# A change to a kernel

A Trainium2 kernel in raw Bass. Each change is traced through the code before it is run; then its result is given, and at the end why.

## The inputs

From the reference program:

~~~python
D_MODEL = 2048
BATCH = 1
SEQ = 256
DEPTH = 1
HEAD_DIM = 128
N_HEADS_DSA = 8
N_HEADS_MOBA = 8
KV_LATENT = 256
IDX_HEADS = 16
IDX_DIM = 64
DSA_TOPK_MAX = 256
MOBA_BLOCK = 256
MOBA_TOPK_MAX = 3
N_MEM = 256
N_HEADS_MEM = 4
D_FF = -(-8 * D_MODEL // (3 * 256)) * 256
ATTN_Q_BLOCK = 128
MOBA_Q_BLOCK = 64
DSA_WIDTH = N_HEADS_DSA * HEAD_DIM
MOBA_WIDTH = N_HEADS_MOBA * HEAD_DIM
MEM_WIDTH = N_HEADS_MEM * HEAD_DIM
SPLIT_SIZES = (DSA_WIDTH, KV_LATENT, IDX_HEADS * IDX_DIM, IDX_DIM, IDX_HEADS,
               MOBA_WIDTH, MOBA_WIDTH, MOBA_WIDTH, D_MODEL, D_MODEL)
IN_WIDTH = sum(SPLIT_SIZES)
ALPHA = (2.0 * DEPTH) ** 0.25
BETA = (8.0 * DEPTH) ** -0.25
LN_EPS = 1e-5
D_MIX = D_MODEL
D_FOURIER = D_MIX // 2
N_FOURIER_GROUPS = 4
FOURIER_GROUP = D_FOURIER // N_FOURIER_GROUPS
D_MLSTM = D_MIX - D_FOURIER
N_MLSTM_HEADS = 4
HEAD_V = D_MLSTM // N_MLSTM_HEADS
HEAD_QK = HEAD_V // 2
D_QK = N_MLSTM_HEADS * HEAD_QK
N_GATES = 4 * N_MLSTM_HEADS
CHUNK = 64
def setup_inputs(seed=0):
    out = dict(first_inputs(seed))
    for name, value in second_inputs(seed + 1).items():
        if name != "x":
            out[name + "_2"] = value
    return out
def setup_inputs(seed=0):
    import zlib
    import numpy as np
    out = dict(_drawn_inputs(seed))
    spreads = {}
    factors = {'b_gate': 8.0,
     'kv_norm_g': 8.0,
     'idx_k_norm_g': 8.0,
     'idx_k_norm_b': 8.0,
     'norm1_w_2': 8.0,
     'mlstm_norm_w_2': 28.144,
     'norm2_w_2': 8.0,
     'b_conv_2': 8.0,
     'norm_f_w_2': 7.681}
    for name, (base, spread) in spreads.items():
        noise = np.random.default_rng([zlib.crc32(name.encode()), seed]).standard_normal(out[name].shape)
        drawn = base * np.exp(spread * noise) if base else spread * noise
        out[name] = __import__('jax').numpy.asarray(drawn.astype(out[name].dtype))
    for name, factor in factors.items():
        out[name] = (out[name] * factor).astype(out[name].dtype)
    return out
~~~

## The kernel

This version passes the check below. Parts that the changes do not touch are left out, as marked.

~~~python
from contextlib import ExitStack
import numpy as np
import concourse.bass as bass
from concourse import mybir
F32 = mybir.dt.float32
F32R = mybir.dt.float32r
BF16 = mybir.dt.bfloat16
I32 = mybir.dt.int32
ALU = mybir.AluOpType
ACT = mybir.ActivationFunctionType
AX_X = mybir.AxisListType.X
P = 128
S = 256
T = S // P
D = 2048
KT = D // P
HD = 128
HEADS = 8
HEADS_MEM = 4
LATENT = 256
IDX_HEADS = 16
IDX_DIM = 64
TOPK = min(256, S // 4)
FF = 5632
FT = FF // P
FC = FF // 512
LH = 4
DV = 256
ADA = 6 * D // P
ALPHA = 2.0 ** 0.25
LN_EPS = 1e-5
# ... lines 32 to 40 stand in the diff
    first = S * kt + skew(n, kt)
    return x[:, first:first + S]
def blocks_of(x, n, b):
    first, step = 2 * b * S + skew(n, 2 * b), S + skew(n, 2 * b + 1) - skew(n, 2 * b)
    return x[:, first:first + 2 * step].rearrange("p (k t) -> p k t", k=2)[:, :, 0:S]
TILES = [("latent", 3), ("q_idx", 8), ("v_moba", 8), ("w_uk", 1), ("w_uv", 1),
         ("qk", 24), ("gate_a", 16), ("gates", 32), ("out1", 16), ("k_mem", 4), ("q_mem", 4), ("v_mem", 4), ("o_mem", 4), ("up1", 8 * FC), ("down1", FT),
         ("lstm_q", 4), ("lstm_gates", 1), ("lstm_k", 4), ("lstm_v", 8), ("lstm_o", 8), ("fourier", 8), ("out2", 16),
         ("up2", 8 * FC), ("down2", FT)]
CHUNKS = [("latent", 1), ("q_idx", 2), ("v_moba", 2), ("w_uk", 2), ("w_uv", 2),
          ("qk", 6), ("gate_a", 4), ("gates", 12), ("k_mem", 1), ("q_mem", 1), ("v_mem", 1), ("up1", 2 * FC), ("lstm_q", 1), ("lstm_gates", 1), ("lstm_k", 1),
          ("lstm_v", 2), ("lstm_o", 2), ("fourier", 2), ("up2", 2 * FC)]
WIDE = [("out1", 16), ("o_mem", 4), ("down1", FT), ("out2", 16), ("down2", FT)]
COLS = [("b_gate", 2 * KT), ("b_ada", ADA), ("norm1", KT), ("norm2", KT), ("norm_m", 8), ("w_conv", 3 * 2 * FT),
# ... lines 55 to 62 left out
CH, _ = starts(CHUNKS)
SRC, _ = starts(WIDE)
# ... lines 65 to 71 left out
        self.eng, self.sem, self.n, self.i, self.per = eng, sem, 0, None, 0
# ... lines 73 to 82 left out
def at(first, i=None, per=0):
    return first if i is None else i * per + first
def two_blocks(nc, x, xt, memt, stream, w_ada, cols, ln_cols, rows, ln_g, ln_b, norm_f, c_row, gate_bias, dft, out, max_store, gate_store):
    with ExitStack() as ctx:
        def sem(name):
            return ctx.enter_context(nc.semaphore(name))
        place = [16512]
        def sb(name, shape, dt=F32, offset=None):
            here = place[0] if offset is None else offset
            if offset is None:
                size = int(np.prod(shape[1:])) * (2 if dt == BF16 else 4)
                place[0] += -(-size // 32) * 32
            return nc.alloc_sbuf_tensor_at(name, shape, dt, offset=here)
        raw = [sb(f"raw{s}", [P, D]) for s in range(4)]
        whi = sb("whi", [P, 4, 1024], F32R)
# ... lines 98 to 107 stand in the diff
        scale_col = sb("scale_col", [P, KT])
        small = sb("small", [P, 128])
        at_pool = place[0] + SHIFT + (at_shi - place[0]) % 1024
        at_pool2 = at_pool + 49152
        shi = sb("shi", [P, 4, S], F32R, at_shi)
        slo = sb("slo", [P, 4, S], F32R, at_shi + 4096)
        gate_row = sb("gate_row", [P, D], F32, at_xhi + 8192)
        gamma_mem = sb("gamma_mem", [P, D], F32, at_xhi)
# ... lines 116 to 128 stand in the diff
        kw = sb("kw", [P, T, IDX_DIM + IDX_HEADS], F32, at_pool + 2048)
        kn = sb("kn", [P, T, 2 * IDX_DIM], F32, at_pool + 3072)
        kc = sb("kc", [P, T, IDX_DIM], F32, at_pool + 4096)
        ksq = sb("ksq", [P, T, IDX_DIM], F32, at_pool + 4608)
        qi = sb("qi", [P, 8, S], F32, at_res)
        idx_r = sb("idx_r", [P, 2, 512], F32, at_res + 8192)
        score = sb("score", [P, T, S], F32, at_res + 12288)
        best8 = sb("best8", [P, T, 8], F32, at_res + 14336)
        wi = sb("wi", [P, T, IDX_HEADS], F32, at_res + 14400)
        kiT = sb("kiT", [P, S], F32, at_res + 14592)
        qs = sb("qs", [P, 2, S], F32, at_res)
        vs = sb("vs", [P, 2, T, HD], F32, at_res + 2048)
        att_ab = sb("att_ab", [P, 2, 384], F32, at_res + 4096)
# ... lines 142 to 144 left out
        sig = sb("sig", [P, 2, 1024], F32, at_res)
        gated_a = sb("gated_a", [P, 1024], F32, at_res + 8192)
        gated_b = sb("gated_b", [P, 1024], F32, at_res + 12288)
        more_hi = {name: sb(f"more_hi_{name}", [P, 4, 1024], F32R, at - SHIFT) for name, at in
                   (("o_mem", at_pool), ("down1", at_pool2 + 16384), ("out2", at_pool2 + 1024), ("down2", at_pool2))}
        more_lo = sb("more_lo", [P, 4, 1024], F32R, at_pool + 16384 - SHIFT)
        place[0] = at_pool2
        kmT = sb("kmT", [P, HEADS_MEM, S])
        vm = sb("vm", [P, T, HEADS_MEM * HD])
        cb = sb("cb", [P, D])
        ada = [sb(f"ada{s}", [P, D]) for s in range(2)]
        gate_a = sb("gate_a", [P, KT, S], F32, place[0] - 2 * 4 * D)
        at_end = place[0]
# ... lines 158 to 164 stand in the diff
        gate_tiles = sb("gate_tiles", [KT, 2, P], F32, place[0])
        row = sb("row", [P, LATENT + 2 * IDX_DIM])
        mod = sb("mod", [P, ADA])
        expo = sb("expo", [P, 4])
# ... lines 169 to 176 stand in the diff
        hid = sb("hid", [P, FT, S], F32, at_pool - SHIFT)
        dhi = sb("dhi", [P, 4, S], F32R, at_pool + 45056 - SHIFT)
        dlo = [sb("dlo1", [P, 4, S], F32R, at_pool2 + 4096 - SHIFT), sb("dlo2", [P, 4, S], F32R, at_pool2 + 28672 + 1024 - SHIFT)]
        silu = sb("silu", [P, 1024], F32, at_pool2 - SHIFT)
        conv = sb("conv", [P, 2, 1024], F32, at_pool2 + 4096)
        gates_in_rows = [gate_row, sb("gate_row2", [P, D], F32, at_pool2 + 20480)]
        xn = sb("xn", [P, T, D], F32, at_pool)
        modulated = sb("modulated", [P, 2, 512], F32, at_pool + 16384)
        so = sb("so", [P, 8, S], F32, at_pool + 16384)
        lq = sb("lq", [P, LH, S], F32, at_pool + 24576)
        lk = sb("lk", [P, LH, S], F32, at_pool + 28672)
        mixT = sb("mixT", [P, KT, S], F32, at_pool + 32768)
        uf = sb("uf", [P, T, 1024], F32, at_pool2)
# ... lines 190 to 212 left out
        ps = ctx.enter_context(nc.psum_tensor("ps", [P, 8, 512], F32))
# ... lines 214 to 245 left out
        hi_ready = sem("hi_ready")
        lo_ready = sem("lo_ready")
        weights_used = sem("weights_used")
        pair_read = [sem(f"pair_read{p}") for p in range(2)]
        x_landed = sem("x_landed")
        xT_landed = [sem(f"xT_landed{q}") for q in range(4)]
        mem_landed = sem("mem_landed")
        mhi_ready = sem("mhi_ready")
        mlo_ready = sem("mlo_ready")
        consts_landed = sem("consts_landed")
        late_landed = sem("late_landed")
        cb_landed = sem("cb_landed")
        cb_ready = sem("cb_ready")
        ln_landed = sem("ln_landed")
# ... lines 260 to 266 stand in the diff
        shi_ready = sem("shi_ready")
        slo_ready = sem("slo_ready")
        var_ready = sem("var_ready")
        rstd_ready = sem("rstd_ready")
        mean_ready = sem("mean_ready")
        sq_ready = sem("sq_ready")
        ln_cols_landed = sem("ln_cols_landed")
        bank_done = sem("bank_done")
        added = sem("added")
        gated_ready = sem("gated_ready")
        shift_ready = sem("shift_ready")
        edge_sq = sem("edge_sq")
        edge_var = sem("edge_var")
        edge_root = sem("edge_root")
# ... lines 281 to 368 left out
        def _(sp):
# ... lines 370 to 381 left out
            for g in range(G // 4 * 4, G):
                sp.wait_ge(lo_ready, 2 * (g - 4) + 2)
                sp.dma_start(raw[g % 4][:], stream[g]).then_inc(raw_landed[g % 4], 16)
            def write(t, k):
                sp.dma_start(out[t * P:(t + 1) * P, cut(k)], xn[:, t, cut(k)]).then_inc(out_landed, 16)
            for k in range(4):
                sp.wait_ge(out_ready, k + 1)
                write(0, k)
            for k in range(2):
                sp.wait_ge(out_ready, 4 + k + 1)
                write(1, k)
                sp.wait_ge(act_out_ready, k + 1)
                write(1, 2 + k)
# ... lines 395 to 401 stand in the diff
            pool.memset(causal[:], 0.0).then_inc(built, 1)
            pool.wait_ge(built, 4)
            pool.affine_select(out=ident[:], in_=ident[:], compare_op=ALU.not_equal, fill=1.0, base=0,
                               pattern=[[-1, P]], channel_multiplier=1).then_inc(built, 1)
            for q0, c0, c1 in ((0, 0, 128), (128, 128, 384)):
                pool.affine_select(out=causal[:, c0:c1], in_=causal[:, c0:c1], compare_op=ALU.is_ge, fill=OUT_OF_SIGHT,
                                   base=q0, pattern=[[-1, c1 - c0]], channel_multiplier=1).then_inc(built, 1)
                pool.iota(iota_i[:, c0:c1], pattern=[[1, c1 - c0]], base=-q0, channel_multiplier=-1).then_inc(built, 1)
            pool.wait_ge(built, 9)
            pool.tensor_copy(dist[:], iota_i[:]).then_inc(built, 1)
            def power(n, w):
                pool.wait_ge(var_ready, n + 1)
                pool.tensor_tensor(rstd(n, 0, w), var(n, 0, w), expo[:, 0:w], ALU.pow).then_inc(rstd_ready, 1)
# ... lines 415 to 432 left out
            for t in range(T):
                for k in range(4):
                    ada_turns(first + 2 + 2 * (up_turns + 4 * t + k), 1, 2)
                    pool.tensor_tensor(res[:, t, cut(k)], res[:, t, cut(k)], gamma_mem[:, cut(k)], ALU.mult).then_inc(mem_scaled, 1)
                    pool.wait_ge(mem_scaled, 4 * t + k + 1)
                    pool.tensor_tensor(res[:, t, cut(k)], res[:, t, cut(k)], beta_mem[:, cut(k)], ALU.add).then_inc(mem_rows_ready, 1)
            ada_turns(first + 2 + 2 * (up_turns + 8), (ADA - first - 2) // 2 - up_turns - 8, 2)
            pool.wait_ge(ada_used, ADA)
            pool.wait_ge(weights_used, through(AT["lstm_q"] - 1))
# ... lines 442 to 471 left out
        def _(act):
# ... lines 473 to 491 left out
            def x_first_upper(b):
                if b % 2 == 0:
                    act.wait_ge(xT_landed[b // 2], 16)
                act.activation(blocks_of(xhi, 1, b), xT[:, 2 * b:2 * b + 2], ACT.Copy).then_inc(xhi_ready, 1)
            def x_upper(n, b0=0, b1=8, bank=0):
                for b in range(b0, b1):
                    act.wait_ge(xT_done, 8 * (n - 2) + b + 1)
                    act.activation(blocks_of(xhi, n, b), ps[:, bank + b].rearrange("p (k t) -> p k t", k=2), ACT.Copy)\
                       .then_inc(xhi_ready, 1)
            def x_upper_scaled(n, b, scale, shift):
# ... lines 502 to 512 left out
                act.activation(blocks_of(xhi, n, b), modulated[:, b % 2].rearrange("p (k t) -> p k t", k=2), ACT.Copy)\
                   .then_inc(xhi_ready, 1)
            def edge_square(e, t, k):
# ... lines 516 to 518 left out
                act.activation(ps[:, 4 * t + k], res[:, t, cut(k)], ACT.Square, bias=shift_of(t) if e < 2 else 0.0,
                               accum_out=square_sums(t, k, 1)).then_inc(edge_sq, 1)
# ... lines 521 to 523 left out
            def normed_squares(t):
                for k in range(4):
                    act.wait_ge(normed[t], k + 1)
                    act.activation(ps[:, 4 * t + k], res[:, t, cut(k)], ACT.Square, accum_out=square_sums(t, k, 1))\
                       .then_inc(edge_sq, 1)
            def centred_rows():
                act.wait_ge(offset_ready, 1)
                for k in range(4):
                    act.activation(res[:, 0, cut(k)], res[:, 0, cut(k)], ACT.Identity, bias=offset_of(0), scale=scale_of(0))\
                       .then_inc(chunk_ready[0], 1)
            def scaled_rows(count):
                act.wait_ge(scale_ready, count)
                for k in range(4):
                    act.activation(xn[:, 0, cut(k)], res[:, 0, cut(k)], ACT.Copy, scale=scale_of(0)).then_inc(chunk_ready[0], 1)
            def root(t, count):
                act.wait_ge(edge_var, count)
# ... lines 540 to 546 left out
            def first_chunk(n, g, scale, shift):
                x_upper_scaled(n, 0, scale, shift)
                x_upper_scaled(n, 1, scale, shift)
                upper(g, halves=(1,))
                upper(g + 1)
                for b in range(2, 8):
                    x_upper_scaled(n, b, scale, shift)
                    upper(g + (b + 2) // 2, halves=(b % 2,))
# ... lines 555 to 585 left out
            act.activation(ckhi[:].rearrange("p c t -> p (c t)"), ps[:, 4], ACT.Copy).then_inc(ckhi_ready, 1)
# ... lines 587 to 609 left out
            for n in range(2):
                read_out(CH["w_uk"] + n, g, tiles4(qk, 24 + 4 * n), half=n + 1)
# ... lines 612 to 615 left out
            g0 = AT["qk"]
            with act.Fori(0, 3) as i:
                for s in range(8):
                    upper(g0 + s + 1, i, 8)
                    if s % 4 == 3:
                        read_out(CH["qk"] + s // 4, g0 + s, qk[:, bass.ds(at(s - 3, i, 8), 4)].rearrange("p k t -> p (k t)"),
                                 i=i, per=8)
            g0, c0 = AT["gate_a"], CH["gate_a"]
            for head in range(HEADS):
                g, q = g0 + 2 * head, head % 4
                for j in range(2):
                    act.activation(qs[:, j], qk[:, 8 * j + head], ACT.Copy).then_inc(qv_ready, 1)
# ... lines 628 to 643 left out
            def gate(n, src, c, i):
# ... lines 645 to 647 left out
                for m in range(4):
                    ins = act.activation(sig[:, n, S * m:S * m + S], src(m), ACT.Sigmoid,
                                         bias=col[:, bass.ds(at(COL["b_gate"] + KT * n + u + m, i, 8), 1)])
# ... lines 651 to 668 left out
            def first_turn(src, hi=shi):
                for s in range(4):
                    act.activation(hi[:, s], src[:, s], ACT.Copy).then_inc(shi_ready, 1)
            def later_turns(name, src, n0, turns, hi=shi):
                g0 = AT[name] + 4 * n0
                def turn(i):
                    for s in range(4):
                        act.activation(hi[:, s], src[:, at(4 * n0 + s, i, 4)], ACT.Copy).then_inc(shi_ready, 1)
# ... lines 677 to 691 left out
            def last_turn(name, src, n0, hi=shi):
                for s in range(4):
                    act.activation(hi[:, s], src[:, 4 * n0 + s], ACT.Copy).then_inc(shi_ready, 1)
# ... lines 695 to 700 left out
            def squares(src, counts, centred, rows=(0, 1), dst=None):
                for t in rows:
                    act.wait_ge(mean_ready if centred else res_ready, counts[t])
                    bias = misc(2 + t) if centred else 0.0
                    act.activation(ps[:, 4 * t:4 * t + 4].rearrange("p b n -> p (b n)") if dst is None else dst[:], src[:, t],
# ... lines 706 to 714 left out
            def mem_upper(part):
                act.wait_ge(mem_landed, 16 * part + 16)
                for q in range(2):
                    k = 8 * part + 4 * q
                    act.activation(mhi[:, k:k + 4], mem_part[:, 4 * q:4 * q + 4], ACT.Copy).then_inc(mhi_ready, 1)
# ... lines 720 to 724 left out
            act.dma_start(res[:], x.rearrange("(t p) d -> p t d", p=P)).then_inc(x_landed, 16)
# ... lines 726 to 731 left out
            squares(res, (1, 2), True, (0,), gate_row)
            g0 = AT["k_mem"]
            upper(g0 + 1)
            squares(res, (1, 2), True, (1,))
# ... lines 736 to 771 left out
            g0, c0 = AT["up1"], CH["up1"]
# ... lines 773 to 778 left out
            first_chunk(3, g0, ln_col, ln_col[:, KT:2 * KT])
# ... lines 780 to 803 left out
            g0 = AT["lstm_q"]
# ... lines 805 to 816 left out
            first_chunk(4, g0, scale_col, mod)
            read_out(CH["lstm_q"], g0 + 3, tiles4(lq, 0))
# ... lines 819 to 888 left out
            g0, c0 = AT["up2"], CH["up2"]
# ... lines 890 to 895 left out
            first_chunk(5, g0, scale_col, mod[:, 3 * KT:4 * KT])
# ... lines 897 to 943 left out
            for k in range(2, 4):
                act.activation(xn[:, 1, cut(k)], xn[:, 1, cut(k)], ACT.Copy, scale=scale_of(1)).then_inc(act_out_ready, 1)
        @block.vector
        def _(dve):
# ... lines 948 to 956 left out
            def x_first_rest(b):
                dve.wait_ge(xhi_ready, b + 1)
                dve.tensor_tensor(blocks_of(xlo, 1, b), xT[:, 2 * b:2 * b + 2], blocks_of(xhi, 1, b).bitcast(F32), ALU.subtract)\
                   .then_inc(xlo_ready, 1)
            def x_rest(n, b0, b1, bank):
                for b in range(b0, b1):
                    dve.wait_ge(xhi_ready, 8 * (n - 1) + b + 1)
                    dve.tensor_tensor(blocks_of(xlo, n, b), ps[:, bank + b].rearrange("p (k t) -> p k t", k=2),
                                      blocks_of(xhi, n, b).bitcast(F32), ALU.subtract)\
# ... lines 966 to 975 left out
            def x_rest_scaled(n, b):
                dve.wait_ge(xhi_ready, 8 * (n - 1) + b + 1)
                dve.tensor_tensor(blocks_of(xlo, n, b), modulated[:, b % 2].rearrange("p (k t) -> p k t", k=2),
                                  blocks_of(xhi, n, b).bitcast(F32), ALU.subtract).then_inc(xlo_ready, 1)
            def first_chunk(n, g, scale, shift):
                x_odd_scaled(n, 1, scale, shift)
                x_rest_scaled(n, 0)
                x_rest_scaled(n, 1)
                rest(g, halves=(1,))
                rest(g + 1, halves=(0,))
                for b in range(2, 8):
                    if b % 2 == 1:
                        x_odd_scaled(n, b, scale, shift)
                    x_rest_scaled(n, b)
                    rest(g + (b + 1) // 2, halves=((b + 1) % 2,))
                rest(g + 4, halves=(1,))
# ... lines 992 to 1045 left out
            dve.tensor_tensor(cklo[:].rearrange("p c t -> p (c t)"), ps[:, 4], ckhi[:].rearrange("p c t -> p (c t)").bitcast(F32),
# ... lines 1047 to 1074 left out
            def best_rounds(n):
                for _ in range(n):
                    order.wait()
                    for t, (work, _, _) in enumerate(seen):
                        order.mark(dve.max(best8[:, t], work))
                    order.wait()
                    for t, (work, _, _) in enumerate(seen):
                        order.mark(dve.match_replace(work, best8[:, t], work, TAKEN))
            g0 = AT["qk"]
# ... lines 1084 to 1103 left out
            c = CH["qk"] + 4
            dve.wait_ge(pair_read[c % 2], reads(c))
            g0 = AT["gate_a"]
            with dve.Fori(0, 2) as i:
                order.enter(i, 24)
                for q in range(4):
# ... lines 1110 to 1132 left out
                    for j in range(2):
                        dve.wait_ge(att_o, at(2 * q + j + 1, i, 8))
                        dve.tensor_scalar(ohi[:, at(8 * j + q, i, 4)], ps[:, 4 + j, 0:S], 1.0, None, ALU.mult).then_inc(att_ohi, 1)
                    for j in range(2):
                        dve.wait_ge(att_ohi, at(2 * q + j + 1, i, 8))
                        dve.tensor_tensor(olo[:, at(8 * j + q, i, 4)], ps[:, 4 + j, 0:S],
                                          ohi[:, at(8 * j + q, i, 4)].bitcast(F32), ALU.subtract).then_inc(att_free, 1)
                order.leave(2)
            def first_turn(name, src, hi=shi, lo=slo):
                for s in range(4):
                    dve.wait_ge(shi_ready, SRC[name] + s + 1)
                    dve.tensor_tensor(lo[:, s], src[:, s], hi[:, s].bitcast(F32), ALU.subtract).then_inc(slo_ready, 1)
# ... lines 1145 to 1149 left out
            def later_turns(name, src, n0, turns, ada0=None, hi=shi, lo=slo):
                g0, k0 = AT[name] + 4 * n0, SRC[name] + 4 * n0
                def turn(i):
                    for s in range(4):
                        dve.wait_ge(shi_ready, at(k0 + s + 1, i, 4))
                        dve.tensor_tensor(lo[:, s], src[:, at(4 * n0 + s, i, 4)], hi[:, s].bitcast(F32), ALU.subtract)\
# ... lines 1156 to 1171 left out
            def last_turn(name, src, n0, hi=shi, lo=slo):
                for s in range(4):
                    dve.wait_ge(shi_ready, SRC[name] + 4 * n0 + s + 1)
                    dve.tensor_tensor(lo[:, s], src[:, 4 * n0 + s], hi[:, s].bitcast(F32), ALU.subtract).then_inc(slo_ready, 1)
# ... lines 1176 to 1196 left out
            def add_rows(g):
                for t in range(T):
# ... lines 1199 to 1202 left out
                    order.mark(dve.scalar_tensor_tensor(out=res[:, t], in0=res[:, t], scalar=ALPHA,
# ... lines 1204 to 1207 left out
            def norm_rows(job, beside):
                dve.wait_ge(ln_landed, 32)
                for t in range(T):
                    dve.wait_ge(sq_ready, t + 1)
                    dve.tensor_scalar(var(job + t), misc(4 + t), 1.0 / D, LN_EPS, ALU.mult, ALU.add).then_inc(var_ready, 1)
                    order.mark(dve.scalar_tensor_tensor(out=res[:, t], in0=res[:, t], scalar=misc(2 + t), in1=gamma[:],
# ... lines 1214 to 1217 left out
                    for d0, d1 in ((0, D),) if t == 0 else ((0, D // 2), (D // 2, D)):
                        dve.scalar_tensor_tensor(out=res[:, t, d0:d1], in0=res[:, t, d0:d1], scalar=rstd(job + t),
# ... lines 1220 to 1225 left out
            def add_bank(e, t, k, g):
                bank_ready(e, t, k, g)
                dve.scalar_tensor_tensor(out=res[:, t, cut(k)], in0=res[:, t, cut(k)], scalar=ALPHA, in1=ps[:, 4 * t + k],
# ... lines 1229 to 1249 left out
            def centred_variance(t, squared):
                dve.wait_ge(edge_sq, squared - 1)
# ... lines 1252 to 1256 left out
                dve.wait_ge(edge_sq, squared)
                dve.scalar_tensor_tensor(out=spread(t), in0=square_sums(t, 3, 1), scalar=1.0 / D, in1=scratch(t, 3), op0=ALU.mult,
                                         op1=ALU.subtract).then_inc(edge_var, 1)
            def mean_square(t, squared):
                dve.wait_ge(edge_sq, squared - 1)
# ... lines 1262 to 1265 left out
                dve.wait_ge(edge_sq, squared)
                dve.scalar_tensor_tensor(out=spread(t), in0=square_sums(t, 3, 1), scalar=1.0 / D, in1=scratch(t, 3), op0=ALU.mult,
                                         op1=ALU.add).then_inc(edge_var, 1)
            def scale_from_root(t, count):
                dve.wait_ge(edge_root, count)
# ... lines 1271 to 1278 left out
                dve.wait_ge(scale_ready, count)
            def offset_from_scale(t):
                dve.tensor_tensor(offset_of(t), minus_mean(t), scale_of(t), ALU.mult).then_inc(offset_ready, 1)
            def gated(e, t, k, g, gate_row):
                bank_ready(e, t, k, g)
                dve.tensor_tensor(xn[:, t, cut(k)], ps[:, 4 * t + k], gate_row[:, cut(k)], ALU.mult).then_inc(gated_ready, 1)
            def add_gated(e, t, k):
                dve.wait_ge(gated_ready, 8 * (e - 2) + 4 * t + k + 1)
                dve.tensor_tensor(res[:, t, cut(k)], res[:, t, cut(k)], xn[:, t, cut(k)], ALU.add).then_inc(added, 1)
# ... lines 1288 to 1296 left out
            def scales(first, norm):
                dve.scalar_tensor_tensor(out=scale_col[:], in0=mod[:, first:first + KT], scalar=1.0,
                                         in1=col[:, COL[norm]:COL[norm] + KT], op0=ALU.add, op1=ALU.mult).then_inc(mod_ready, 1)
            def mem_rest(part):
                for q in range(2):
                    k = 8 * part + 4 * q
                    dve.wait_ge(mhi_ready, 2 * part + q + 1)
                    dve.tensor_tensor(mlo[:, k:k + 4], mem_part[:, 4 * q:4 * q + 4], mhi[:, k:k + 4].bitcast(F32), ALU.subtract)\
# ... lines 1305 to 1348 left out
            g0, c0, n0 = AT["up1"], CH["up1"], 4 * ADA_OUT + 4
            def centre(k):
                dve.tensor_scalar(res[:, 1, cut(k)], res[:, 1, cut(k)], minus_mean(1), scale_of(1), ALU.add, ALU.mult)\
# ... lines 1352 to 1370 left out
            first_chunk(3, g0, ln_col, ln_col[:, KT:2 * KT])
# ... lines 1372 to 1397 left out
            scales(KT, "norm1")
            g0 = AT["lstm_q"]
            dve.wait_ge(mem_rows_ready, 8)
            dve.wait_ge(ln_landed, 96)
            def scaled_rows():
                for k in range(4):
                    dve.tensor_scalar(xn[:, 1, cut(k)], res[:, 1, cut(k)], scale_of(1), None, ALU.mult).then_inc(chunk_ready[1], 1)
            def widen(t, k, squared):
                dve.wait_ge(edge_sq, squared)
                order.mark(dve.scalar_tensor_tensor(out=res[:, t, cut(k)], in0=res[:, t, cut(k)], scalar=minus_mean(t),
                                                    in1=gamma[:, cut(k)], op0=ALU.add, op1=ALU.mult))
            def normalise(t):
                order.wait()
                for k in range(4):
                    dve.scalar_tensor_tensor(out=res[:, t, cut(k)], in0=res[:, t, cut(k)], scalar=scale_of(t), in1=beta[:, cut(k)],
# ... lines 1413 to 1441 left out
            first_chunk(4, g0, scale_col, mod)
# ... lines 1443 to 1536 left out
            def mirrored(h):
# ... lines 1538 to 1541 left out
                for first, cos0, sin0, count in ((1, 0, half - 1, half), (2, half + 1, 0, half - 1)):
                    cos, sin = cosines[:, :, cos0:cos0 + count], sines[:, :, sin0:sin0 + count]
# ... lines 1544 to 1546 left out
            for n in range(4):
                g = AT["lstm_o"] + 4 * n
                rest(g + 1)
                if n == 0:
                    dve.wait_ge(g_cols_T, 1)
                    dve.tensor_copy(lcols[:].rearrange("p a n -> p (a n)"), ps[:, 6, 0:32]).then_inc(g_cols, 1)
                    dve.tensor_copy(gate_tiles[:], ps[0:KT, 6, P:3 * P].rearrange("p (n q) -> p n q", n=2)).then_inc(gate_tiles_ready, 1)
# ... lines 1554 to 1587 left out
            scales(4 * KT, "norm2")
            last_turn("out2", mixT, 3)
            dve.wait_ge(gate_landed[0], 16)
            g0, c0 = AT["up2"], CH["up2"]
# ... lines 1592 to 1603 left out
            first_chunk(5, g0, scale_col, mod[:, 3 * KT:4 * KT])
            dve.memset(misc(40), 0.0).then_inc(conv_done, 1)
            def side_taps(q, side, i):
# ... lines 1607 to 1610 left out
                bank = pair(c0 + q)
                to, fro = (1, 0) if side == 0 else (0, 1)
                for m in range(4):
                    tap = at(COL["w_conv"] + 4 * FT * side + FT * q + m, i, 4)
                    ins = dve.scalar_tensor_tensor(
                        out=conv[:, q, S * m + to:S * m + to + S - 1], in0=bank[:, S * m + fro:S * m + fro + S - 1],
# ... lines 1617 to 1650 left out
            first_gated(3, G - 1, gates_in_rows[1])
            mean_square(0, 36)
            scale_from_root(0, 9)
            for k in range(4):
                dve.scalar_tensor_tensor(out=xn[:, 0, cut(k)], in0=res[:, 0, cut(k)], scalar=scale_of(0), in1=gamma[:, cut(k)],
                                         op0=ALU.mult, op1=ALU.mult).then_inc(out_ready, 1)
            for k in range(4):
                second_gated(3, k, G - 1, gates_in_rows[1])
                dve.wait_ge(added, 8 * 3 + 4 + k + 1)
                dve.tensor_tensor(xn[:, 1, cut(k)], res[:, 1, cut(k)], gamma[:, cut(k)], ALU.mult).then_inc(weighted, 1)
            mean_square(1, 40)
            scale_from_root(1, 10)
            for k in range(2):
# ... lines 1664 to 1672 stand in the diff
                if b >= 4:
                    pe.wait_ge(xlo_ready, 8 * (n - 1) + b - 3)
                for f in range(2):
                    k = 2 * b + f
# ... lines 1677 to 1691 stand in the diff
            def blocks_in(hi, lo):
                return (lambda kt: hi[:, kt]), (lambda kt: lo[:, kt])
            def bank_pair(c, i=None, per=0):
                if c >= 2:
                    pe.wait_ge(pair_read[c % 2], at(c // 2, i, per))
            def product(g, half, c, form, left, k0, ks, width, first, last, i=None, per=0, fresh=None):
                h = 2 * g + half
                if fresh is not None:
                    pe.wait_ge(xlo_ready, 8 * (fresh - 1) + (k0 + ks + 1) // 2)
                pe.wait_ge(lo_ready, at(h + 1, i, 2 * per))
                hi, lo = (w[:, h % 4, 0:ks * width].rearrange("p (k n) -> p k n", k=ks) for w in (whi, wlo))
                lhi, llo = left
                for k in range(ks):
                    kt = k0 + k
                    begins, ends = first and k == 0, last and k == ks - 1
                    for m in range(width // P if form == "T" else T):
                        for n, (w, a) in enumerate(((hi, lhi), (hi, llo), (lo, lhi))):
                            if form == "T":
                                o = ps[:, 2 * (c % 2) + m // 2, S * (m % 2):S * (m % 2) + S]
                                ins = pe.matmul(o, w[:, k, P * m:P * m + P], a(kt), start=begins and n == 0 and m % 2 == 0,
                                                stop=ends and n == 2, skip_group_check=True)
                            else:
                                o = ps[:, 2 * (c % 2) + m, 0:width]
                                ins = pe.matmul(o, a(kt)[:, P * m:P * m + P], w[:, k, :], start=begins and n == 0,
                                                stop=ends and n == 2, skip_group_check=True)
# ... lines 1717 to 1725 left out
            def wide_tile(g, k, s, i=None, left=(shi, slo), first=False, reads_of=(), rows_first=False):
# ... lines 1727 to 1735 left out
                for n_step, (half, t) in enumerate(steps):
# ... lines 1737 to 1745 left out
                    for a, w in ((hi, whi), (hi, wlo), (lo, whi)):
                        for n in range(2):
                            ins = pe.matmul(ps[:, 4 * t + 2 * half + n], a[:, s, P * t:P * t + P],
                                            w[:, h % 4, 512 * n:512 * n + 512], start=first and a is hi and w is whi, stop=False,
                                            skip_group_check=True)
# ... lines 1751 to 1756 left out
            def first_two(g, k, left, reads_of):
                hi, lo = left
                steps = [(1, 0, 0), (1, 1, 0), (1, 0, 1), (0, 1, 0), (0, 0, 0), (1, 1, 1), (0, 0, 1), (0, 1, 1)]
                for n_step, (t, half, s) in enumerate(steps):
# ... lines 1761 to 1767 left out
                    for m, (a, w) in enumerate(((hi, whi), (hi, wlo), (lo, whi))):
                        for n in range(2):
                            ins = pe.matmul(ps[:, 4 * t + 2 * half + n], a[:, s, P * t:P * t + P],
                                            w[:, h % 4, 512 * n:512 * n + 512], start=s == 0 and m == 0, stop=False,
                                            skip_group_check=True)
# ... lines 1773 to 1776 left out
            def last_four(name, g, k, left):
# ... lines 1778 to 1785 left out
                def step(t, s, n, a, w, m):
                    return pe.matmul(ps[:, 4 * t + n], a[:, s, P * t:P * t + P], w[:, 512 * (n % 2):512 * (n % 2) + 512],
                                     start=begins and s == 0 and m == 0, stop=s == 3 and m == 2, skip_group_check=True)
# ... lines 1789 to 1808 left out
                        if n == 3 or (n == 1 and s < 3):
                            ins.then_inc(weights_used, 1)
                        elif s == 3:
                            ins.then_inc(bank_done, 1)
            def wide(name, turns, left=(shi, slo), reads_of=(), rows_first=False):
                g0, k0 = AT[name], SRC[name]
                if turns > 1:
                    if name == "down2":
                        first_two(g0, k0, left, reads_of)
                    for s in range(2 if name == "down2" else 0, 4):
                        wide_tile(g0 + s, k0 + s, s, None, left, s == 0, reads_of, s == 0 and rows_first)
                    with pe.Fori(0, turns - 1 if name == "out1" else turns - 2) as i:
                        for s in range(4):
# ... lines 1822 to 1829 stand in the diff
                        n == 5, fresh=1)
            g, c = AT["q_idx"], CH["q_idx"]
            bank_pair(c)
            for s in range(4):
                for half in range(2):
                    product(g + s, half, c, "T", tokens(1), 4 * s + 2 * half, 2, 512, s == 0 and half == 0, s == 3 and half == 1)
                if s == 2:
                    pe.wait_ge(built, 5)
                    pe.wait_ge(ck_ready, 2)
                    for k in range(2):
                        for t in range(T):
                            ins = pe.transpose(ps[:, 4, S * k + P * t:S * k + P * t + P], ckv[:, t, P * k:P * k + P], ident[:])
                    ins.then_inc(small_T, 1)
# ... lines 1843 to 1850 left out
            for s in range(8):
# ... lines 1852 to 1856 left out
                for t in range(T):
                    for h in (2 * s, 2 * s + 1):
                        r0 = IDX_DIM * (h % 2)
                        ins = pe.matmul(ps[:, 4 + h % 4, S * t:S * t + S], qi[r0:r0 + IDX_DIM, s, P * t:P * t + P],
                                        kiT[r0:r0 + IDX_DIM, :], start=True, stop=True, skip_group_check=True)
# ... lines 1862 to 1866 left out
            for name, form in (("w_uk", "T"), ("w_uv", "N")):
                for half in range(2):
                    bank_pair(CH[name] + half)
                    product(AT[name], half, CH[name] + half, form, blocks_in(ckhi, cklo), 0, 2, 512, True, True)
            with pe.Fori(0, 3) as i:
                for q in range(2):
                    chunk(AT["qk"] + 4 * q, CH["qk"] + q, "T", tokens(1), i=i, per=8, chunks=1)
            pe.wait_ge(idx_relu, IDX_HEADS)
            g0, c0 = AT["gate_a"], CH["gate_a"]
            with pe.Fori(0, 2) as i:
                for q in range(4):
# ... lines 1878 to 1880 left out
                    for n in range(4):
                        product(g0 + 2 * q + n // 2, n % 2, c, "T", tokens(1), 8 * (q % 2) + 2 * n, 2, 512, q % 2 == 0 and n == 0,
                                q % 2 == 1 and n == 3, i, 8)
                        if n == 0:
                            pe.wait_ge(qv_ready, at(4 * q + 4, i, 16))
                            pe.wait_ge(att_free, at(2 * q + 1, i, 8))
                            for j, k0 in enumerate((24, 16)):
                                key = qk[:, at(k0 + q, i, 4)]
                                pe.matmul(ps[:, 4 + j, 0:128], qs[:, j, 0:128], key[:, 0:128], start=True, stop=True,
                                          skip_group_check=True)
                                pe.matmul(ps[:, 4 + j, 128:384], qs[:, j, 128:256], key, start=True, stop=True,
                                          skip_group_check=True).then_inc(att_scores, 1)
# ... lines 1893 to 1899 left out
                        if n == 3:
                            for j in range(2):
                                pe.wait_ge(att_pT_ready, at(2 * q + j + 1, i, 8))
                                pe.matmul(ps[:, 4 + j, 0:S], vs[:, j, 0], att_pT[:, j, 0:256], start=True, stop=False,
                                          skip_group_check=True)
                                pe.matmul(ps[:, 4 + j, P:S], vs[:, j, 1], att_pT[:, j, 256:384], start=False, stop=True,
                                          skip_group_check=True).then_inc(att_o, 1)
# ... lines 1907 to 1911 left out
            with pe.Fori(0, 2) as i:
                for unit in range(2):
                    g, c = g0 + 8 * unit, c0 + 3 * unit
                    chunk(g, c, "T", blocks_in(ohi, olo), 2, 0, i, 16, 3, beside=heads_beside)
                    chunk(g + 2, c + 1, "T", tokens(1), i=i, per=16, chunks=3)
                    chunk(g + 6, c + 2, "T", blocks_in(ohi, olo), 2, 8, i, 16, 3)
            wide("out1", 4, reads_of=(c0 + 10, c0 + 11))
            def queries_beside(half):
                if half in (6, 7):
                    pe.wait_ge(res_ready, 3)
                    for b in range(4 * half - 24, 4 * half - 20):
                        if b >= 4:
                            pe.wait_ge(xlo_ready, 8 + b - 3)
                        for f in range(2):
                            k = 2 * b + f
                            for t in range(T):
                                ins = pe.transpose(ps[:, 4 + b % 4, S * f + P * t:S * f + P * t + P], res[:, t, P * k:P * k + P],
                                                   ident[:])
                        ins.then_inc(xT_done, 1)
            def scores_beside(half):
                if half == 0:
                    pe.wait_ge(pair_read[CH["q_mem"] % 2], reads(CH["q_mem"]))
                    for h in range(HEADS_MEM):
                        for t in range(T):
                            ins = pe.matmul(ps[:, 4 + h, S * t:S * t + S], qmT[:, h, P * t:P * t + P], kmT[:, h], start=True,
                                            stop=True, skip_group_check=True)
# ... lines 1938 to 1946 left out
                                                   mem_p[:, h, S * t + P * k:S * t + P * k + P], ident[:])
                        ins.then_inc(m_T, 1)
            pe.wait_ge(mean_ready, 1)
            pe.wait_ge(mlo_ready, 4)
            chunk(AT["k_mem"], CH["k_mem"], "T", blocks_in(mhi, mlo), beside=queries_beside)
            chunk(AT["q_mem"], CH["q_mem"], "T", tokens(2), fresh=2)
            spare = 2 * (CH["q_mem"] % 2)
            chunk(AT["v_mem"], CH["v_mem"], "N", blocks_in(mhi, mlo), beside=scores_beside)
            pe.wait_ge(pair_read[CH["v_mem"] % 2], reads(CH["v_mem"]))
            for h in range(HEADS_MEM):
                pe.wait_ge(m_pT, h + 1)
                for k in range(2):
                    ins = pe.matmul(ps[:, 4 + h, 0:S], vm[:, k, HD * h:HD * h + HD], mem_pT[:, h, S * k:S * k + S],
# ... lines 1960 to 1972 stand in the diff
                product(g, half, c, "T", tokens(4), 8 * half, 8, P, half == 0, half == 1)
            chunk(AT["lstm_k"], CH["lstm_k"], "T", tokens(4))
            chunk(AT["lstm_v"], CH["lstm_v"], "N", tokens(4))
            chunk(AT["lstm_v"] + 4, CH["lstm_v"] + 1, "N", tokens(4))
            def gate_columns():
                pe.wait_ge(g_floor, 1)
                for n, src in enumerate((g_a, g_m)):
                    for d in range(2):
                        for t in range(T):
                            q = 16 * n + 8 * d + 4 * t
                            pe.transpose(ps[:, 6, q:q + LH], src[:, d, P * t:P * t + P], ident[0:LH, 0:LH])
                for n, first in enumerate((2 * KT, 5 * KT)):
                    ins = pe.transpose(ps[0:KT, 6, P + P * n:P + P * n + P], mod[:, first:first + KT], ident[:])
                ins.then_inc(g_cols_T, 1)
            def l_products(h):
# ... lines 1988 to 1991 left out
                for st in range(T):
                    ins = pe.matmul(ps[:, 5, S * st:S * st + S], lk[:, h, P * st:P * st + P], lq[:, h], start=True, stop=True,
                                    skip_group_check=True)
                ins.then_inc(l_st, 1)
            def l_values(h):
                pe.wait_ge(l_p, h + 1)
                for d in range(2):
                    for t in range(T):
                        mine = [b for b in BLOCKS if b[0] == d and b[2] <= P * t < b[3]]
                        for n, (_, st, t0, _, c0) in enumerate(mine):
                            q = c0 + P * t - t0
                            ins = pe.matmul(ps[:, 4 + 2 * d + t, 0:DV + 1], lp[:, q:q + P], lv[:, st, h, 0:DV + 1], start=n == 0,
                                            stop=n == len(mine) - 1, skip_group_check=True)
# ... lines 2005 to 2023 left out
            def f_tokens(h):
                c = CH["fourier"] + h // 2
                pe.wait_ge(pair_read[c % 2], reads(c))
                for f in range(2):
                    o = ps[:, bank_of(h), S * f:S * f + S]
                    for part in range(2):
                        left = uf[:, part, S * h + P * f:S * h + P * f + P]
                        if part == 0:
                            ins = pe.matmul(o[:, 64:192], left, dftc[:, 512:640], start=f == 0, stop=f == 1, skip_group_check=True)
                        else:
                            for outer in range(2):
                                ins = pe.matmul(o[:, 192 * outer:192 * outer + 64], left, dftc[:, 640 + 64 * outer:704 + 64 * outer],
                                                start=False, stop=f == 1, skip_group_check=True)
                ins.then_inc(f_first, 1)
            def f_width(h):
                pe.wait_ge(f_halved, h + 1)
                for part, k0, width in ((0, 0, P + 1), (1, P + 1, P - 1)):
                    for fo in range(2):
                        o = 2 * (P + 1) * part + width * fo
                        ins = pe.matmul(ps[:, bank_of(h), o:o + width], dftc[:, 2 * P * part + P * fo:2 * P * part + P * fo + P],
                                        fa[h][:, fo, k0:k0 + width], start=part + fo == 0, stop=part + fo == 2,
                                        skip_group_check=True)
                ins.then_inc(f_second, 1)
            f_tokens(0)
            f_tokens(1)
            l_values(LH - 1)
            f_tokens(2)
            f_tokens(3)
            f_width(0)
            f_width(1)
            f_width(2)
            f_width(3)
# ... lines 2056 to 2062 stand in the diff
                    chunk(AT["up2"] + 8 + 4 * q, CH["up2"] + 2 + q, "T", tokens(5), i=i, per=8, chunks=1)
            wide("down2", FC, (dhi, dlo[1]), (CH["up2"] + 2 * FC - 2, CH["up2"] + 2 * FC - 1))
def tiles_by_chunk(w):
    k, n = w.shape
    return w.reshape(k // 512, 4, P, n // 512, 512).transpose(3, 0, 2, 1, 4).reshape(n // 512, k // 512, P, D)
def tiles_of_latent(w):
    return w.reshape(2, P, 2, 512).transpose(1, 2, 0, 3).reshape(1, P, D)
def tile_of_gates(w):
    out = np.zeros((P, KT, 4, 32), w.dtype)
    out[..., 0:LH] = w.reshape(KT, P, 4, LH).transpose(1, 0, 2, 3)
    return out.reshape(1, P, D)
def weight_stream(a):
    flat = lambda w: w.reshape(-1, P, D)
# ... lines 2076 to 2085 left out
    up1 = tiles_by_chunk(a["w_ffn_in"][0])
    up1 = np.concatenate([up1[:FC], up1[FC:]], axis=1)
    up2 = tiles_by_chunk(a["w_up_2"])
    up2 = np.concatenate([up2[:FC], up2[FC:]], axis=1)
    few = LATENT + IDX_DIM + IDX_HEADS
    latent = np.zeros((6, P, 1024), w_in.dtype)
    rows = np.concatenate([o["c_kv"], o["k_idx"]], axis=1).reshape(KT, P, few)
    for k in range(KT):
# ... lines 2094 to 2098 left out
    parts = [
# ... lines 2100 to 2103 left out
        flat(tiles_by_chunk(o["ga"])), flat(gates), flat(a["w_out"][0]), flat(kv[0]), flat(tiles_by_chunk(a["w_q_mem"][0])), flat(kv[1]), flat(a["w_o_mem"][0]), flat(up1),
        flat(a["w_ffn_out"][0]), flat(tiles_by_chunk(w_in2[:, 1024:1536])), tile_of_gates(w_in2[:, 4096:4112]), flat(tiles_by_chunk(w_in2[:, 1536:4096])),
        flat(tiles_by_chunk(w_in2[:, 0:1024])), flat(w_out2), flat(up2), flat(a["w_down_2"]),
    ]
    return np.concatenate(parts, axis=0)
def kernel(**inputs):
# ... lines 2110 to 2114 left out
    def blocks_of_tokens(v):
        return v.reshape(S, KT, P).transpose(2, 1, 0)
# ... lines 2117 to 2155 left out
~~~

## The check

Each version is built for the chip and then run in the instruction-level simulator with its race detector on. The run must end, and the outputs must be finite and agree with the reference within bounds. A version can fail by a data race, a semaphore race, a deadlock, NaN or inf, wrong values, a read of memory that it has not written, or a refusal by the build. The simulator fills memory that was never written with NaN and refuses most reads of bytes that still belong to an earlier tile.

## Change 1, to the kernel above

~~~diff
--- before.py
+++ after.py
@@ -32,9 +32,10 @@
 RMS_EPS = 1e-6
 OUT_OF_SIGHT = -1e30
 TAKEN = -3e38
-SHIFT = 64
+SHIFT = 128
+BEHIND = 16
 APART = 256
-SKEW = [(112,)] * 6
+SKEW = [(112,), (112,), (16,), (112,), (120,), (96,)]
 def skew(n, kt):
     return SKEW[n][min(kt, len(SKEW[n]) - 1)] // 4
 def block_of(x, n, kt):
@@ -98,10 +99,10 @@
         wlo = sb("wlo", [P, 4, 1024], F32R)
         at_shi = place[0]
         at_xhi = place[0]
-        xhi = sb("xhi", [P, KT * S + 112 // 4], F32R)
+        xhi = sb("xhi", [P, KT * S + 128 // 4], F32R)
         at_xlo = at_xhi + 4 * KT * S + APART
         place[0] = at_xlo
-        xlo = sb("xlo", [P, KT * S + 112 // 4], F32R)
+        xlo = sb("xlo", [P, KT * S + 128 // 4], F32R)
         at_res = place[0]
         res = sb("res", [P, T, D])
         col = sb("col", [P, NCOL])
@@ -116,13 +117,17 @@
         beta_mem = sb("beta_mem", [P, D], F32, at_xhi + 8192)
         gamma = sb("gamma", [P, D], F32, at_xlo)
         beta = sb("beta", [P, D], F32, at_xlo + 8192)
+        def behind(name, blocks, at):
+            lead = (32 - BEHIND) // 4
+            tile = sb(name, [P, lead + blocks * S], F32R, at - 32)
+            return tile[:, lead:lead + blocks * S].rearrange("p (k t) -> p k t", t=S)
         qk = sb("qk", [P, 32, S], F32, at_pool)
-        ohi = sb("ohi", [P, 16, S], F32R, at_pool)
-        olo = sb("olo", [P, 16, S], F32R, at_pool + 16384)
+        ohi = behind("ohi", 16, at_pool)
+        olo = behind("olo", 16, at_pool + 16384)
         vall = sb("vall", [P, T, D], F32, at_pool + 32768)
         xT = sb("xT", [P, KT, S], F32, at_pool + 32768)
-        mhi = sb("mhi", [P, KT, S], F32R, at_pool)
-        mlo = sb("mlo", [P, KT, S], F32R, at_pool + 16384)
+        mhi = behind("mhi", KT, at_pool)
+        mlo = behind("mlo", KT, at_pool + 16384)
         mem_part = sb("mem_part", [P, KT // 2, S], F32, at_xhi + 8192)
         merged = sb("merged", [P, KT, S], F32, at_pool + 32768)
         ckv = sb("ckv", [P, T, LATENT], F32, at_pool)
@@ -158,7 +163,6 @@
         place[0] += 4096
         ident = sb("ident", [P, P])
         ones = sb("ones", [P, P])
-        warm = sb("warm", [P, 512], BF16)
         dist = sb("dist", [P, 384])
         causal = sb("causal", [P, 384])
         chosen = sb("chosen", [P, 384])
@@ -169,8 +173,8 @@
         ln_col = sb("ln_col", [P, 2 * KT])
         edge = sb("edge", [P, 64])
         assert place[0] <= 229344, place[0]
-        ckhi = sb("ckhi", [P, 2, S], F32R, at_pool + 8192)
-        cklo = sb("cklo", [P, 2, S], F32R, at_pool + 10240)
+        ckhi = behind("ckhi", 2, at_pool + 8192)
+        cklo = behind("cklo", 2, at_pool + 10240)
         qmT = sb("qmT", [P, HEADS_MEM, S], F32, at_pool + 32768)
         mem_p = sb("mem_p", [P, HEADS_MEM, T * S], F32, at_pool + 32768 + 8192)
         mem_pT = sb("mem_pT", [P, HEADS_MEM, T * S], F32, at_xhi + 8192)
@@ -260,7 +264,6 @@
         ada_landed = [sem(f"ada_landed{s}") for s in range(2)]
         ada_used = sem("ada_used")
         built = sem("built")
-        warm_built = sem("warm_built")
         xT_done = sem("xT_done")
         xhi_ready = sem("xhi_ready")
         xlo_ready = sem("xlo_ready")
@@ -395,7 +398,6 @@
             sp.wait_ge(out_landed, 16 * 4 * T)
         @block.gpsimd
         def _(pool):
-            pool.memset(warm[:], 1.0).then_inc(warm_built, 1)
             pool.memset(ident[:], 0.0).then_inc(built, 1)
             pool.memset(ones[:], 1.0).then_inc(built, 1)
             pool.memset(expo[:], -0.5).then_inc(built, 1)
@@ -1664,9 +1666,6 @@
                 dve.tensor_scalar(xn[:, 1, cut(k)], xn[:, 1, cut(k)], scale_of(1), None, ALU.mult).then_inc(out_ready, 1)
         @block.tensor
         def _(pe):
-            def keep_busy(count, bank=0):
-                for _ in range(count):
-                    pe.matmul(ps[:, bank], warm[:, 0:P], warm[:], start=True, stop=True, skip_group_check=True)
             def transposed_block(n, src, b):
                 for t in range(T):
                     pe.wait_ge(chunk_ready[t], 4 * (n - 3) + b // 2 + 1)
@@ -1677,15 +1676,12 @@
                     for t in range(T):
                         ins = pe.transpose(ps[:, 4 + b % 4, S * f + P * t:S * f + P * t + P], src[:, t, P * k:P * k + P], ident[:])
                 ins.then_inc(xT_done, 1)
-            def first_chunk(n, name, src, squared, waiting):
+            def first_chunk(n, name, src):
                 def blocks_beside(half):
                     if half + 2 < 8:
                         transposed_block(n, src, half + 2)
-                pe.wait_ge(edge_sq, squared)
-                keep_busy(waiting)
                 transposed_block(n, src, 0)
                 transposed_block(n, src, 1)
-                keep_busy(7)
                 chunk(AT[name], CH[name], "T", tokens(n), fresh=n, beside=blocks_beside)
             def tokens(n):
                 return (lambda kt: block_of(xhi, n, kt)), (lambda kt: block_of(xlo, n, kt))
@@ -1822,8 +1818,6 @@
                             wide_tile(g0 + 4 + s, k0 + 4 + s, s, i, left)
                 if name != "out1":
                     last_four(name, g0 + 4 * turns - 4, k0 + 4 * turns - 4, left)
-            pe.wait_ge(warm_built, 1)
-            keep_busy(22, 7)
             g, c = AT["latent"], CH["latent"]
             for n in range(6):
                 product(g + n // 2, n % 2, c, "N", tokens(1), 3 * n, min(3, KT - 3 * n), LATENT + IDX_DIM + IDX_HEADS, n == 0,
@@ -1960,13 +1954,13 @@
                                     start=k == 0, stop=k == 1, skip_group_check=True)
                 ins.then_inc(m_o, 1)
             wide("o_mem", 1)
-            first_chunk(3, "up1", res, 4, 14)
+            first_chunk(3, "up1", res)
             chunk(AT["up1"] + 4, CH["up1"] + 1, "T", tokens(3))
             with pe.Fori(0, FC - 1) as i:
                 for q in range(2):
                     chunk(AT["up1"] + 8 + 4 * q, CH["up1"] + 2 + q, "T", tokens(3), i=i, per=8, chunks=1)
             wide("down1", FC, (dhi, dlo[0]), (CH["up1"] + 2 * FC - 2, CH["up1"] + 2 * FC - 1))
-            first_chunk(4, "lstm_q", xn, 17, 54)
+            first_chunk(4, "lstm_q", xn)
             g, c = AT["lstm_gates"], CH["lstm_gates"]
             bank_pair(c)
             for half in range(2):
@@ -2056,7 +2050,7 @@
             l_transposed(LH - 1)
             pe.wait_ge(f_read, 2 * LH)
             wide("out2", 4, rows_first=True)
-            first_chunk(5, "up2", xn, 28, 20)
+            first_chunk(5, "up2", xn)
             chunk(AT["up2"] + 4, CH["up2"] + 1, "T", tokens(5))
             with pe.Fori(0, FC - 1) as i:
                 for q in range(2):
~~~

### Trace

1. The diff, hunk by hunk.
 - `SHIFT` goes from 64 to 128, `BEHIND = 16` is new, and `SKEW` becomes (112, 112, 16, 112, 120, 96) by `n`.
 - `xhi` and `xlo` gain 4 elements.
 - `behind()` is new. `ohi`, `olo`, `mhi` and `mlo` start 16 bytes earlier relative to `at_pool`.
 - `warm` is removed (1024 bytes).
 - `ckhi` and `cklo` go through `behind()`.
 - `warm_built` and the `pool.memset` of `warm` are removed.
 - `keep_busy` is removed, and with it the PE wait on `edge_sq` in `first_chunk`. Its three calls lose arguments.
 - The start-up wait on `warm_built` and the 22 matmuls into bank 7 are removed.

2. `SKEW` and the widths. The largest skew is 120 // 4 = 30 elements. `block_of` for kt = 15 ends at 256·15 + 30 + 256 = 4126, and the width is now 4096 + 32 = 4128. `blocks_of` for b = 7 has step 256 and starts at 14·256 + 30, so it also ends at 4126. The wider `xhi` is 16512 bytes, while `xlo` starts at 16384 + 256 = 16640. `xlo` took 16496 bytes rounded to 16512 and now takes 16512, so `at_res` does not move. In bounds.

3. `SHIFT`. `place[0]` before the pool is unchanged, so `at_pool` rises by 64.
 - `hid` spans at_pool − 128 to at_pool + 44928. `dhi` starts at 44928 and ends at 49024.
 - `silu` starts at at_pool2 − 128, which is at_pool + 49024, and ends at at_pool2 + 3968, where `dlo1` starts.
 - `dlo2` spans at_pool2 + 29568 to 33664, and `gate_row2` ends at at_pool2 + 28672.
 - `small` ends 128 bytes or more below `at_pool`, so the −128 and −32 starts hit no live tensor there.
 - The total grows by 64 and falls by 1024, so the assert at 229344 still holds.

4. The removed warm-up. `built` reaches 4 through `ident`, `ones`, `expo` and `causal`, none of which was `warm`; `pool.wait_ge(built, 4)` still counts right. The printed users of `warm` go with it. Per the Trainium skill's TensorE page, activity sets the PE clock gate, so losing these matmuls costs time and not values.

5. The removed `pe.wait_ge(edge_sq, squared)`. Could a transpose now hit a bank that ACT still fills with squares? `edge_square` and `normed_squares` write `ps[:, 4 * t + k]`, and `transposed_block` writes banks 4 + b % 4, the banks of t = 1. It waits on `chunk_ready[t]` for both rows. The row 1 chunks use `scale_of(1)`, which comes from the root of a variance formed after `dve.wait_ge(edge_sq, squared)`. The squares of t = 1 are therefore complete first. Row 0 has the same chain: `centred_rows` waits on `offset_ready` and `scaled_rows` on `scale_ready`. The old threshold for `up1` was 4, row 0 only, which fits the scratch matmuls in bank 0. The later products into the low banks wait on `xlo_ready` through `fresh=n`, behind the transposes. No collision is opened.

6. The geometry of `behind`. lead = (32 − 16)/4 = 4 elements and the tile starts at `at` − 32, so data starts at `at` − 16. `ohi` data spans −16 to 16368 relative to at_pool, and `olo` spans 16368 to 32752. The tiles overlap only in unused lead. Starts are multiples of 4 bytes, as F32R needs. Views are contiguous per partition, so the `"p c t -> p (c t)"` form of `ckhi` stays one run.

7. `ckhi` spans 8176 to 10224 and `cklo` 10224 to 12272. The small tensors printed (`ckv`, `kw`, `kn`, `kc`, `ksq`) end by 5120. `qk[:, 7]` (7168 to 8192) is written by the qk loop, whose matmuls follow the `w_uk` and `w_uv` products on PE; MATMULs complete in program order. Closed.

8. `mhi` and `mlo` span −16 to 32752. They replace `ohi` and `olo` over the same 16-byte-shifted span, and `merged` and `xT` begin at 32768. `more_hi` for `o_mem` (−128 to 16256) overlapped `mhi` before as well. The shift brings no new neighbour.

9. `ohi` and `olo` against `qk`, which still starts at `at_pool`. Each slot is 1024 bytes. Before the change `ohi[s]` lay exactly on `qk[s]`, and `olo[s]` on `qk[16 + s]`, so each head replaced only its own queries and keys. Now `ohi[s]` covers 1024·s − 16 to 1024·s + 1008, so it also covers the last four tokens, 252 to 255, of `qk[s − 1]`. Is that neighbour already consumed?

10. Heads by hand. ACT copies `qs[:, j]` from `qk[:, 8 * j + head]`; PE takes keys `qk[:, at(k0 + q, i, 4)]` for k0 = 24, 16. DVE writes `ohi[:, at(8 * j + q, i, 4)]`.
 - Head 0, j = 0: `ohi[0]` spills below `at_pool`, into free bytes.
 - Head 0, j = 1: `ohi[8]` starts at byte 8176 and `qk[7]` ends at 8192. `qk[7]` holds the j = 0 query of head 7, which is not yet read.
 - Head 0, `olo[0]` starts at 16368, in the tail of `qk[15]`, the j = 1 query of head 7.
 - Head 0, `olo[8]` starts at 24560, in the tail of `qk[23]`, the j = 1 key of head 7.
 - Head 4 (i = 1, q = 0): `ohi[4]` and `ohi[12]` hit `qk[3]` and `qk[11]`, already consumed by head 3.
 - Head 7: `ohi[7]` and `ohi[15]` hit slots 6 and 14, consumed.
 Only the group edges fail, and all three victims belong to head 7.

11. Is this a race or an ordered overwrite? PE waits `att_free` ≥ 2·q + 1 + 8·i before a head's scores, and DVE increments `att_free` twice per head after `olo`. `qs` has one slot per j, so refilling it for head 7 must follow head 6's scores, and those follow head 0's writes. The ACT waits at lines 628 to 643 are left out, but the printed single buffer needs that order. The key read on PE is behind `att_free` directly. So the bytes are overwritten in order, and head 7 reads finite, wrong data.

12. Size of the damage. For tokens 252 to 255, head 7's j = 0 query becomes head 0's j = 1 output rounded to F32R; its j = 1 query and key tails become low-order remainders, near zero. Softmax stays finite. Two of sixteen heads are wrong in four rows, and the later Fourier and mLSTM stages mix tokens. The bound is not printed, so a loose one could absorb it.

13. Weighing. Widths, space, semaphores and banks close. The certain fault on every schedule is the 16-byte spill of `ohi[8]`, `olo[0]` and `olo[8]` into head 7's unread operands. It is ordered, so the likeliest outcome is finite values that differ from the reference; the remaining doubt is the size of the bound.

Verdict before the run: it gives wrong values (chance of passing: 27 in 100).

### Result

The version read memory that it had not written, or went out of bounds.

~~~text
RuntimeError: Attempt to read data for sbuf tensor qk_68 (id: 25) accessed memory that's potentially conflicting with
  - ohi_69 (line 96, 
~~~

## Trying a fix

Steps 9 and 10 found it: the refused read is of qk_68, the conflicting tile ohi_69; the message is cut after "line 96, ". Each output slot must again cover exactly its own qk slot, so qk moves 16 bytes down, keeping ohi and olo where the change put them.

~~~diff
--- before.py
+++ after.py
@@ -118,9 +118,9 @@
         gamma = sb("gamma", [P, D], F32, at_xlo)
         beta = sb("beta", [P, D], F32, at_xlo + 8192)
-        def behind(name, blocks, at):
+        def behind(name, blocks, at, dt=F32R):
             lead = (32 - BEHIND) // 4
-            tile = sb(name, [P, lead + blocks * S], F32R, at - 32)
+            tile = sb(name, [P, lead + blocks * S], dt, at - 32)
             return tile[:, lead:lead + blocks * S].rearrange("p (k t) -> p k t", t=S)
-        qk = sb("qk", [P, 32, S], F32, at_pool)
+        qk = behind("qk", 32, at_pool, F32)
         ohi = behind("ohi", 16, at_pool)
         olo = behind("olo", 16, at_pool + 16384)
~~~

With qk data from -16 to 32752 relative to at_pool, ohi[s] covers only qk[s] and olo[s] only qk[16 + s], as before the change; ckhi and cklo again cover slots 8 to 11. No space total or count moves. The risk is that qk is now a view, indexed with bass.ds and by left-out helpers such as tiles4, or that a second fault follows. The same indexing already builds for ohi, so a pass is likely. Chance of passing: 83 in 100.

The patched version passed the check.

The run confirms that moving `qk` with `behind` passes the check; the patched version was not run on a chip. The patch cures the overlap without added order, keeps every line of the change for `ohi` and `olo`, and gives up only the old start of `qk`. "The same indexing already builds for ohi" is too wide: printed `ohi` lines use `at(...)` and `hi[:, kt]`, not `bass.ds`.

## Why change 1 failed

The rule comes from the check: the simulator refuses most reads of bytes that another tensor has since taken, whether or not the overwrite is ordered. Before the change, equal starts and equal 1024-byte slots protected these lines, since a head's outputs replaced only operands that the head had used. The cut message names neither the slot nor the instruction. By the indices of step 10 it is `qk[7]` under `ohi[8]`, which ACT copies for head 7; ACT's waits before that copy are left out.

By the addresses and the order in the code, a chip would be harmed too: head 7 would use overwritten queries and a key.

The trace in hindsight. Steps 9 and 10 hold, and their slots and bytes recount correctly. The first false step is the end of step 11, "head 7 reads finite, wrong data": in the run a read of `qk` was refused, so no such data was used. Step 13 built on it and went wrong: "It is ordered, so the likeliest outcome is finite values that differ from the reference". It assumed that an ordered overwrite reaches the comparison of outputs.

The check printed before the run says that the simulator "refuses most reads of bytes that still belong to an earlier tile". `qk` and `ohi` are separate `sb` allocations, so a read of `qk` can meet that refusal before any output is compared. Step 12 weighed the size of the numerical error, which the run never reached.

The two further victims in step 10, `qk[15]` under `olo[0]` and `qk[23]` under `olo[8]`, are the same fault. The patched version does not have them, because all three tensors share the 16-byte offset there.

To carry over. When one of several tensors laid over the same bytes is moved, compare slot boundaries with every tensor that shares them, including the slots at the edges of each head group. If a later read finds bytes another tensor has written, forecast the simulator's refusal, which meets most such reads, ahead of wrong values, even where semaphores order the two.
